# A change to a kernel

A Trainium2 kernel in raw Bass. Each change is traced through the code before it is run; then its result is given, and at the end why.

## The inputs

From the reference program:

~~~python
D_MODEL = 1024
BATCH = 1
SEQ = 512
DEPTH = 1
HEAD_DIM = 64
MIX_WIDTH = D_MODEL
RWKV_WIDTH = MIX_WIDTH // 2
FOX_WIDTH = MIX_WIDTH - RWKV_WIDTH
RWKV_HEADS = RWKV_WIDTH // HEAD_DIM
FOX_HEADS = FOX_WIDTH // HEAD_DIM
DECAY_LORA = 64
AAA_LORA = 64
GATE_LORA = 128
RWKV_IN = 3 * RWKV_WIDTH + DECAY_LORA + AAA_LORA + GATE_LORA
FOX_IN = 3 * FOX_WIDTH + FOX_HEADS
IN_WIDTH = RWKV_IN + FOX_IN
RWKV_SPLITS = [RWKV_WIDTH, 2 * RWKV_WIDTH, 3 * RWKV_WIDTH,
               3 * RWKV_WIDTH + DECAY_LORA, 3 * RWKV_WIDTH + DECAY_LORA + AAA_LORA]
FOX_SPLITS = [FOX_WIDTH, 2 * FOX_WIDTH, 3 * FOX_WIDTH]
Q_BLOCK = 128
N_EXPERTS = 32
TOP_K = 4
D_FF = D_MODEL
MOE_BLOCK = 128
SWIGLU_ALPHA = 1.702
SWIGLU_LIMIT = 7.0
RMS_EPS = 1e-5
RWKV_GN_EPS = 64e-5
kernel_name = "hymba_rwkv7_fox_moe_layer"
_drawn_inputs = setup_inputs
def setup_inputs(seed: int = 0) -> dict:
    key = jax.random.key(seed)
    ks = jax.random.split(key, 25)
    L = DEPTH
    f32 = jnp.float32
    def nrm(k, shape, scale):
        return scale * jax.random.normal(k, shape, f32)
    return {
        "x": jax.random.normal(ks[0], (BATCH, SEQ, D_MODEL), f32),
        "attn_norm_g": 1.0 + nrm(ks[1], (L, D_MODEL), 0.02),
        "w_in": nrm(ks[2], (L, D_MODEL, IN_WIDTH), D_MODEL ** -0.5),
        "rwkv_mu": jax.random.uniform(ks[3], (L, RWKV_IN), f32),
        "rwkv_w0": jax.random.uniform(ks[4], (L, RWKV_WIDTH), f32, -6.0, -0.5),
        "rwkv_w_up": nrm(ks[5], (L, DECAY_LORA, RWKV_WIDTH), 0.5 * DECAY_LORA ** -0.5),
        "rwkv_a0": nrm(ks[6], (L, RWKV_WIDTH), 0.5),
        "rwkv_a_up": nrm(ks[7], (L, AAA_LORA, RWKV_WIDTH), AAA_LORA ** -0.5),
        "rwkv_g_up": nrm(ks[8], (L, GATE_LORA, RWKV_WIDTH), GATE_LORA ** -0.5),
        "rwkv_k_k": 0.85 + nrm(ks[9], (L, RWKV_WIDTH), 0.02),
        "rwkv_k_a": 1.0 + nrm(ks[10], (L, RWKV_WIDTH), 0.02),
        "rwkv_r_k": nrm(ks[11], (L, RWKV_HEADS, HEAD_DIM), 0.1),
        "rwkv_ln_w": 1.0 + nrm(ks[12], (L, RWKV_WIDTH), 0.02),
        "rwkv_ln_b": nrm(ks[13], (L, RWKV_WIDTH), 0.01),
        "fox_f_bias": jax.random.uniform(ks[14], (L, FOX_HEADS), f32, 1.0, 4.0),
        "fox_out_g": 1.0 + nrm(ks[15], (L, FOX_WIDTH), 0.02),
        "w_out": nrm(ks[16], (L, MIX_WIDTH, D_MODEL), MIX_WIDTH ** -0.5),
        "ffn_norm_g": 1.0 + nrm(ks[17], (L, D_MODEL), 0.02),
        "router_w": nrm(ks[18], (L, D_MODEL, N_EXPERTS), D_MODEL ** -0.5),
        "router_b": nrm(ks[19], (L, N_EXPERTS), 0.01),
        "expert_w1": nrm(ks[20], (L, N_EXPERTS, D_MODEL, 2 * D_FF), D_MODEL ** -0.5),
        "expert_b1": nrm(ks[21], (L, N_EXPERTS, 2 * D_FF), 0.01),
        "expert_w2": nrm(ks[22], (L, N_EXPERTS, D_FF, D_MODEL), D_FF ** -0.5),
        "expert_b2": nrm(ks[23], (L, N_EXPERTS, D_MODEL), 0.01),
        "final_norm_g": 1.0 + nrm(ks[24], (D_MODEL,), 0.02),
    }
def setup_inputs(seed=0):
    import zlib
    import numpy as np
    out = dict(_drawn_inputs(seed))
    spreads = {}
    factors = {'rwkv_w_up': 2.772,
     'rwkv_k_k': 3.683,
     'rwkv_ln_w': 3.328,
     'rwkv_ln_b': 6.506,
     'expert_b1': 8.0,
     'expert_b2': 8.0,
     'final_norm_g': 2.852}
    for name, (base, spread) in spreads.items():
        noise = np.random.default_rng([zlib.crc32(name.encode()), seed]).standard_normal(out[name].shape)
        drawn = base * np.exp(spread * noise) if base else spread * noise
        out[name] = __import__('jax').numpy.asarray(drawn.astype(out[name].dtype))
    for name, factor in factors.items():
        out[name] = (out[name] * factor).astype(out[name].dtype)
    return out
~~~

## The kernel

This version passes the check below. Parts that the changes do not touch are left out, as marked.

~~~python
import concourse.bass as bass
from concourse import mybir
from contextlib import ExitStack
import math
def hymba_layer(nc, x, attn_norm_g, w_in, mu, w0, w_up, a0, a_up, g_up, k_k, k_a, r_k, ln_w, ln_b,
                f_bias, out_g, w_out, ffn_norm_g, router_w, router_b, w1, b1, w2, b2, final_norm_g, out):
    f32 = mybir.dt.float32
    f32r = mybir.dt.float32r
    bf16 = mybir.dt.bfloat16
    i32 = mybir.dt.int32
    u32 = mybir.dt.uint32
    ALU = mybir.AluOpType
    ACT = mybir.ActivationFunctionType
    AX = mybir.AxisListType.X
    P = 128
    T, D = x.shape[1], x.shape[2]
    TT, KT = T // P, D // P
    H, N = r_k.shape[1], r_k.shape[2]
    HW = H * N
    JT = HW // P
# ... lines 21 to 28 left out
    NS = 96
# ... lines 30 to 37 left out
    UNITS = W1U + W2U
# ... lines 39 to 47 left out
    DB = 1 << LOW
    ND = C // DB
    RMS_EPS, GN_EPS = 1e-5, 64e-5
    SPARE = P
# ... lines 52 to 54 left out
    h2_rows = nc.dram_tensor("h2_rows", [T + SPARE, D], f32).ap()
    x_sum = nc.dram_tensor("x_sum", [T + SPARE, D], f32).ap()
    ctx = ExitStack()
    with ctx:
        end_of = {}
        def sb(name, shape, dt=f32):
            tensor = ctx.enter_context(nc.sbuf_tensor(name, shape, dt))
            end_of[name] = nc.sbuf_base
            return tensor
        def rounded(name, owner, owner_words, first_word, shape):
            return nc.alloc_sbuf_tensor_at(name, shape, f32r, offset=end_of[owner] - 4 * (owner_words - first_word))
        def sem(name):
            return ctx.enter_context(nc.semaphore(name))
# ... lines 68 to 74 left out
        def region(t2d, off, size):
            return t2d[:, off:off + size]
# ... lines 77 to 119 left out
        KAR = per_chunk(*(region(m, 0, H * 2 * C).rearrange("p (h t) -> p h t", h=H) for m in (qkf, CTf)))
        BR = per_chunk(*(region(m, o, H * C).rearrange("p (h t) -> p h t", h=H) for m, o in ((qkf, 2 * H * C), (Lf, 0))))
        MV = per_chunk(region(qkf, 3 * H * C + HW, HW), region(Lf, H * C + HW, HW))
# ... lines 123 to 126 left out
        U = per_chunk(region(fv2, TT * HW + 2 * HW, HW), region(XTf, HW, HW))
        sbf = shiftbuf[:, :, :].rearrange("p b t -> p (b t)")
# ... lines 129 to 143 left out
        xg = region(ARf, 0, 2 * D).rearrange("p (b d) -> p b d", b=2)
        act = region(ARf, 2 * D, FT * P)
        glu_t = [region(ARf, 3 * D + p * CW, CW) for p in range(2)]
        lin_t = [region(sbf, p * CW, CW) for p in range(2)]
# ... lines 148 to 161 left out
        onehot = region(BKf, 0, TT * TOPK * E).rearrange("p (t k e) -> p t k e", t=TT, e=E)
        slotk = region(BKf, CW, TT * TOPK * E).rearrange("p (t k e) -> p t k e", t=TT, e=E)
# ... lines 164 to 170 stand in the diff
        biasrows = region(ARf, 0, 2 * CW)
        VR = {}
# ... lines 173 to 196 left out
        stepm = sb("stepm", [P, OFF + T])
# ... lines 198 to 216 left out
        fst = sb("fst", [P, H])
# ... lines 218 to 220 left out
        gst = sb("gst", [P, 3, H])
        iotaE = sb("iotaE", [P, E])
        iotaO = sb("iotaO", [P, NOVF])
        lane = sb("lane", [P, 2])
        iotaS = sb("iotaS", [P, NS])
# ... lines 226 to 230 left out
        tokid = sb("tokid", [P, TT], i32)
# ... lines 232 to 235 left out
        Msel = sb("Msel", [P, TT, E], bf16)
# ... lines 237 to 241 left out
        pos = sb("pos", [P, TT, E])
        fox_rms_of = pos[:, 0, :].rearrange("p (t h) -> p t h", t=TT)
# ... lines 244 to 247 left out
        ovf_row = sb("ovf_row", [NS, E])
        ovf_at = sb("ovf_at", [NS, E], i32)
# ... lines 250 to 255 stand in the diff
        gates_of = tok_gate[:, :, :, :].bitcast(f32)[:, :, :, 1]
        all_gates = sb("all_gates", [P, TT, 3, E])
# ... lines 258 to 263 left out
        idx = sb("idx", [NS, 2], i32)
# ... lines 265 to 334 left out
        h2_stored = [sem(f"h2_stored{t}") for t in range(TT)]
        idx_copied = sem("idx_copied")
# ... lines 337 to 348 left out
        ovf_diag_ready = sem("ovf_diag_ready")
        ovf_full = sem("ovf_full")
# ... lines 351 to 357 stand in the diff
        waited = sem("waited")
        xg_loaded = [sem(f"xg_loaded{q}") for q in range(2)]
# ... lines 360 to 366 left out
        xt_full = sem("xt_full")
        x_hi_ready = sem("x_hi_ready")
# ... lines 369 to 380 left out
        store_done = [sem(f"store_done{q}") for q in range(2)]
# ... lines 382 to 391 left out
        for tt in range(TT):
# ... lines 393 to 435 left out
        def prepare(tt):
            tokens = [("vt", tt), ("bt", tt), ("kt", tt)]
            masked = [("KAR", tt, g, jj) for jj in range(2) for g in range(2)] + [("BR", tt, g) for g in range(2)]
            return [("kt", tt)] if tt == 0 else tokens + masked
        def between(a, b):
            st, taken = [], 0
            for n, stage in enumerate(a):
                st.append(stage)
                while taken * len(a) < (n + 1) * len(b) and taken < len(b):
                    st.append(b[taken])
                    taken += 1
                if stage[0] == "fox":
                    st.append(("foxT", stage[1]))
            return st
        fox_stages = [("fox", i) for i in range(FOX_STEPS)]
        rwkv_stages = [("KAR", 0, g, 0) for g in range(2)] + [("fvT", JT - 1), ("fox", 0)] + [("KAR", 0, g, 1) for g in range(2)] + [("foxT", 0)] \
            + [("fox", 1)] + [("BR", 0, g) for g in range(2)] + [("foxT", 1)] + [("fox", 2)] + [("vt", 0), ("bt", 0)] + [("foxT", 2)] \
            + [("fox", 3), ("foxT", 3)]
        rwkv_stages += between(fox_stages[FOX_ALONE:], by_halves((0, 1)))
        recurrence = between(inversion((2, 3)),
# ... lines 456 to 473 stand in the diff
        def inside(tt, half):
            return {(2, 0): 0, (3, 0): 1, (3, 1): 2}.get((tt, half))
        nth_of = {0: 0, 1: 0, "r": 0, "p": 0}
        for st in rwkv_stages:
# ... lines 478 to 492 left out
            elif kind == "foT":
                put(st, 6 + tt % 2)
            elif kind == "Yfrom":
                put(("Y", tt), 7)
            elif kind in ("U", "state", "yT"):
                put(st, 6)
            elif kind in ("vt", "bt", "kt", "KAR", "BR", "MV") and tt < 3:
                put(st, 4 + nth_of["p"] % (4 if tt == 0 and kind in ("KAR", "BR") else 2))
                nth_of["p"] += 1
            elif kind not in ("Y", "x0", "frms", "fscale"):
                put(st, nth_of["r"] % 6)
                nth_of["r"] += 1
        def filled(eng, *name):
            b, n = plan[name]
            eng.wait_ge(bank_full[b], n + 1)
        def emptied(eng, *name):
            b, n = plan[name]
            eng.wait_ge(bank_free[b], n + 1)
        def free_of(name):
            return bank_free[plan[name][0]]
        def wait_lo(eng, i, n):
            eng.wait_ge(lo_ready, i * (2 * UNITS) + (n + 1 + RAW))
        def wait_used(eng, i, n):
            eng.wait_ge(unit_used, i * (2 * UNITS) + (n + 1 + HI))
# ... lines 517 to 529 left out
        def _(sp):
# ... lines 531 to 541 left out
            at = 0
            for src in (attn_norm_g, mu, w0, a0, k_k, k_a, None, out_g, ffn_norm_g):
                v = r_k[0].rearrange("h n -> (h n)") if src is None else src[0]
                n = v.shape[0] // P
                sp.dma_start(vec_rows[at:at + n, :], v.rearrange("(j p) -> j p", p=P)).then_inc(vec_in, 16)
# ... lines 547 to 558 left out
            def write_blocks(j):
                sp.wait_ge(scm_ready, j + 1)
                for k in range(ND):
                    at = slice(k * DB, (k + 1) * DB)
                    sp.dma_start(diag_in[j, k].rearrange("m r c -> r m c"), L_all[at, j, :, at]).then_inc(diag_written[j // 2], 16)
# ... lines 564 to 567 left out
            def write_inverses(f):
# ... lines 569 to 574 left out
                for k in range(ND):
                    at = slice(k * DB, (k + 1) * DB)
# ... lines 577 to 606 left out
            for r in range(FIRST):
                sp.sem_inc(raw_loaded[r], 16)
            for k in range(RAW - 2):
                load_w1(sp, 0, k, FIRST + k)
            for tt in range(TT):
# ... lines 612 to 618 left out
                sp.dma_start(h2_rows[tt * P:(tt + 1) * P, :], h2row[:, tt, :]).then_inc(h2_stored[tt], 16)
            for tt in range(TT):
                sp.wait_ge(h2_stored[tt], 16)
            sp.wait_ge(xt_full, 2)
# ... lines 623 to 655 left out
            for q in range(2):
                sp.wait_ge(store_done[q], npairs * 16 + 16)
# ... lines 658 to 665 left out
        def _(pool):
            steps = [0]
            def step(ins):
                steps[0] += 1
                ins.then_inc(pool_step, 1)
                pool.wait_ge(pool_step, steps[0])
# ... lines 672 to 678 left out
            pool.sem_inc(consts_ready, 1)
# ... lines 680 to 683 left out
            pool.sem_inc(consts_ready, 1)
# ... lines 685 to 716 left out
            pool.sem_inc(consts_ready, 1)
            step(nc.gpsimd.iota(iotaEi[:, :], pattern=[[1, E]], base=0, channel_multiplier=0))
            step(nc.gpsimd.iota(iotaOi[:, :], pattern=[[1, NOVF]], base=0, channel_multiplier=0))
            step(nc.gpsimd.iota(tokid[:, :], pattern=[[P, TT]], base=0, channel_multiplier=1))
            step(nc.gpsimd.iota(iotaSi[:, :], pattern=[[1, NS]], base=1, channel_multiplier=0))
            step(nc.gpsimd.tensor_copy(iotaS[:, :], iotaSi[:, :]))
            step(nc.gpsimd.tensor_copy(ones_b[:, :], stepm[:, OFF + P:OFF + 2 * P]))
            step(nc.gpsimd.tensor_copy(ahead_b[:, :], stepm[:, OFF - 1:OFF - 1 + P]))
            step(nc.gpsimd.tensor_copy(iotaE[:, :], iotaEi[:, :]))
# ... lines 726 to 731 stand in the diff
            step(nc.gpsimd.iota(zero_i[:, :, 0], pattern=[[0, E]], base=T, channel_multiplier=1))
            step(nc.gpsimd.tensor_copy(tok_gate[:, :, :, 0], tokid[:, :].unsqueeze(2).to_broadcast([P, TT, TOPK])))
            pool.sem_inc(consts_ready, 1)
# ... lines 735 to 737 left out
            for q, rows in enumerate((h2_rows, x_sum)):
                pool.dma_start(rows[T:T + SPARE, :], zrow).then_inc(store_done[q], 16)
# ... lines 740 to 744 left out
            def substitute(f, s):
# ... lines 746 to 750 left out
                if s == 1:
                    pool.sem_inc(diag_inverted[f], 1)
# ... lines 753 to 759 left out
            def scale_y(tt):
# ... lines 761 to 771 left out
                step(nc.gpsimd.tensor_tensor(Yq, Yq, lnb[:, :], ALU.add))
                step(nc.gpsimd.tensor_tensor(Yc, Yc, Yq, ALU.add))
# ... lines 774 to 776 left out
            for st in rwkv_stages:
# ... lines 778 to 794 left out
                if kind == "yT" and tt >= 2:
                    scale_y(tt)
                if st in (("KAR", 1, 0, 0), ("KAR", 2, 0, 0)):
                    scale_y(tt - 1)
            filled(pool, "Y", TT - 1)
# ... lines 800 to 805 stand in the diff
                        slot_tokens, bass.IndirectOffsetOnAxis(ap=sloti[:, tt, k:k + 1], axis=0),
                        tok_gate[:, tt, k, :], None).then_inc(tokens_stored, 16)
            pool.wait_ge(tokens_stored, 16 * TT * TOPK)
# ... lines 809 to 820 stand in the diff
                pool.indirect_dma_start(xg[0:NS, q, :], None, h2_rows,
                                        bass.IndirectOffsetOnAxis(ap=idx[:, q:q + 1], axis=0))\
                    .then_inc(xg_loaded[q], 16)
            def add_rows(i, q, b, first=False):
                if first and q == 0:
                    pool.wait_ge(b2_in, 16 * TT)
                    pool.wait_ge(store_done[0], 16)
                nc.gpsimd.tensor_copy(idy[:, q:q + 1], idx_all[:, bass.ds(b, 1), 0]).then_inc(idy_copied, 1)
                pool.wait_ge(idy_copied, b + 2)
                pool.wait_ge(y_scaled, b + 2)
                pool.wait_ge(store_done[1 - q], i * 16 + 16 * q)
                pool.sem_inc(waited, 1)
# ... lines 833 to 841 stand in the diff
                pool.wait_ge(sums_started[tt], 16)
                pool.wait_ge(b2_taken, tt + 1)
                pool.dma_start(x_sum[tt * P:(tt + 1) * P, :], b2_rows[tt], accum_op=ALU.add).then_inc(b2_in, 16)
            add_rows(1, 0, 0, True)
            gather(4, 0)
            add_rows(1, 1, 1)
            def overflow_tokens(j, q, counted):
                nc.gpsimd.tensor_copy(ovf_col[:, q:q + 1], ovf_at[:, bass.ds(j, 1)]).then_inc(ovf_offset, 1)
                pool.wait_ge(ovf_offset, counted)
                pool.sem_inc(waited, 1)
                pool.indirect_dma_start(ovf_pair[:, q, :], None, slot_tokens,
                                        bass.IndirectOffsetOnAxis(ap=ovf_col[:, q:q + 1], axis=0)).then_inc(ovf_in, 16)
                pool.wait_ge(ovf_in, counted * 16)
                nc.gpsimd.tensor_copy(idx_all[:, bass.ds(j + E, 1), :], ovf_pair[:, q:q + 1, :]).then_inc(ovf_placed, 1)
                pool.wait_ge(ovf_placed, counted)
                pool.sem_inc(waited, 1)
            pool.wait_ge(tables_ready, 1)
            with pool.Fori(2, E // 2) as i:
                for q in range(2):
                    gather(i * 2 + (q + 1), 1 - q)
# ... lines 862 to 867 left out
            with pool.Fori(E // 2, NB // 2) as i:
                with pool.If(i < npairs):
                    for q in range(2):
                        gather(i * 2 + (q + 1), 1 - q)
# ... lines 872 to 876 left out
        def fox_out_T(act, qb):
# ... lines 878 to 880 left out
            ins.then_inc(free_of(("foT", qb)), 1)
        @block.scalar
        def _(act):
            steps = [0]
            def step(ins):
                steps[0] += 1
                ins.then_inc(act_step, 1)
                act.wait_ge(act_step, steps[0])
# ... lines 889 to 918 left out
            def v_transposed(j):
                filled(act, "fvT", j)
                if j == 0:
                    for q in range(2):
                        act.wait_ge(store_done[q], 16)
                    act.wait_ge(zeros_stored, 16 * (EXTRA + 1))
                nc.scalar.copy(foxv[:, :, j * P:(j + 1) * P], bank[plan[("fvT", j)][0]][:, :].rearrange("p (t c) -> p t c", t=TT))\
                    .then_inc(free_of(("fvT", j)), 1)
            def bonus_out(j):
                filled(act, "bonus", j)
                nc.scalar.copy(bonus[:, :, 2 * j:2 * j + 2], bank[plan[("bonus", j)][0]][:, 0:2 * TT].rearrange("p (t g) -> p t g", g=2))\
                    .then_inc(free_of(("bonus", j)), 1)
            act.wait_ge(vec_ready, 1)
            nth = 0
            for i, m in enumerate(U_ORDER):
# ... lines 934 to 937 left out
                if m < 14:
                    if nth >= 2:
                        act.wait_ge(mixed, nth - 1)
                    nc.scalar.copy(shiftbuf[:, nth % 2, 1:T + 1], src).then_inc(free_of(("u", m)), 1)
                    nth += 1
                elif m < 18:
                    nc.scalar.mul(fqk[:, 0, m - 14, :], src, float(N) ** -0.5).then_inc(free_of(("u", m)), 1)
                elif m < 22:
                    nc.scalar.copy(fqk[:, 1, m - 18, :], src).then_inc(free_of(("u", m)), 1)
                else:
# ... lines 948 to 951 left out
                    nc.scalar.copy(shiftbuf[:, m % 2, 1:T + 1], src).then_inc(free_of(("u", m)), 1)
                if m == 13:
# ... lines 954 to 956 left out
                    act.sem_inc(lora_ready, 1)
# ... lines 958 to 963 left out
                if m == 3:
                    act.wait_ge(consts_ready, 3)
                    for j in range(JT):
                        for nm, dst, bias in (("z", decay_s, "w0"), ("a", aT, "a0")):
                            filled(act, nm, j)
                            nc.scalar.activation(dst[:, j, :], bank[plan[(nm, j)][0]][:, :], ACT.Sigmoid,
                                                 bias=vec(bias, j)).then_inc(free_of((nm, j)), 1)
                if m == 11:
                    for tt in range(TT):
                        filled(act, "g", tt)
                        nc.scalar.copy(G[:, tt, :], bank[plan[("g", tt)][0]][:, :]).then_inc(free_of(("g", tt)), 1)
# ... lines 975 to 996 left out
            def exponentials(i):
# ... lines 998 to 1002 left out
                nc.scalar.activation(fP[:, i % 2, 0:keys], bank[i % 2][:, 0:keys], ACT.Exp, bias=nmx[:, i:i + 1],
                                     accum_out=rsum[:, i:i + 1]).then_inc(free_of(("S", qb, h)), 1)
# ... lines 1005 to 1010 left out
            def move(name, dst, src):
                filled(act, *name)
                nc.scalar.copy(dst, src).then_inc(free_of(name), 1)
# ... lines 1014 to 1024 left out
            for st in rwkv_stages:
# ... lines 1026 to 1054 left out
                elif kind == "o":
                    if st == ("o", TT - 1, 1):
                        filled(act, "o", TT - 1, 0)
                        act.sem_inc(hi_ready, FIRST)
# ... lines 1059 to 1101 left out
            def x_high(b):
                act.wait_ge(xt_full, b + 2)
                nc.scalar.copy(slots_of(x_hi), turned).then_inc(x_hi_ready, 1)
            def x_high_first():
                act.wait_ge(first_half_turned, 1)
                nc.scalar.copy(slots_of(x_hi)[:, 0], first_turned[:, 0]).then_inc(first_half_hi, 1)
                act.wait_ge(xt_full, 2)
# ... lines 1109 to 1112 left out
            def scale_rows(q, b, stores, i, n_after, src=y_banks):
                act.wait_ge(store_done[q], stores * 16)
                wait_used(act, i, n_after)
                nc.scalar.mul(ob[0:NS, q, :].rearrange("p (h f) -> p h f", h=2), src,
                              slot_gates[:, bass.ds(b, 1)]).then_inc(y_scaled, 1)
# ... lines 1118 to 1121 left out
            def block_work(i, q, last=False):
# ... lines 1123 to 1134 left out
                if not last:
                    x_high(b + 1)
            x_high_first()
            for k in range(2, W1U):
                high_part(0, FIRST + k)
            act.wait_ge(gates_set, TT)
# ... lines 1141 to 1148 stand in the diff
                if tt < TT - 1:
                    act.wait_ge(sums_started[tt + 1], 16)
# ... lines 1151 to 1165 left out
            x_high(2)
# ... lines 1167 to 1201 left out
        def _(pe):
            def begin(*name):
                b, n = plan[name]
                if n > 0:
                    pe.wait_ge(bank_free[b], n)
                return bank[b]
            def end(ins, *name):
                ins.then_inc(bank_full[plan[name][0]], 1)
            pe.sem_inc(unit_used, HI + FIRST)
# ... lines 1211 to 1338 left out
            def token_tile_T(st, src):
                ps = begin(*st)
                for j in range(JT):
                    ins = nc.tensor.transpose(ps[:, j * P:(j + 1) * P], src(j), ident[:, :])
                end(ins, *st)
            def positions(tt):
                ps = begin("pos", tt)
                pe.wait_ge(sel_ready, tt + 1)
                for t2 in range(tt):
                    nc.tensor.matmul(ps[:, 0:E], ones_b[:, :], Msel[:, t2, :], start=(t2 == 0), stop=False, skip_group_check=True)
                ins = nc.tensor.matmul(ps[:, 0:E], ahead_b[:, :], Msel[:, tt, :], start=(tt == 0), stop=True, skip_group_check=True)
                if tt == TT - 1:
                    for t2 in range(TT):
                        ins = nc.tensor.matmul(ps[:, E:2 * E], ones_b[:, :], Msel[:, t2, :], start=False, stop=(t2 == TT - 1),
                                               skip_group_check=True)
                end(ins, "pos", tt)
            def first_tokens(tt):
                if tt == 0:
                    for b in range(6, 8):
                        pe.wait_ge(bank_free[b], uses[b])
                    pe.sem_inc(xt_full, 1)
                if tt < TT - 1:
# ... lines 1361 to 1367 stand in the diff
                                           skip_group_check=True)
                    if tt == TT - 1 and k == KT // 2 - 1:
                        ins.then_inc(first_half_turned, 1)
                if tt == TT - 1:
                    ins.then_inc(xt_full, 1)
# ... lines 1373 to 1378 left out
            for st in rwkv_stages:
# ... lines 1380 to 1389 left out
                if kind == "foT":
                    fo_transposes(tt)
                    continue
                if kind == "X0":
                    ps = begin(*st)
# ... lines 1395 to 1484 left out
                elif kind == "state":
# ... lines 1486 to 1493 left out
                    end(ins, *st)
                elif kind == "Y":
                    emptied(pe, "U", tt)
                    pe.wait_ge(scores_masked, 6 * tt + 6)
                    for h in range(H):
                        hv = slice(h * N, (h + 1) * N)
                        ins = nc.tensor.matmul(bank[7][:, hv], BR[tt][:, h, :], U[tt][:, hv], start=False, stop=True,
                                               skip_group_check=True)
                    end(ins, *st)
                elif kind == "yT":
                    ps = begin(*st)
# ... lines 1505 to 1507 left out
                    end(ins, *st)
                elif kind == "o":
                    if st == ("o", 0, 0):
                        for qb in range(TT):
                            emptied(pe, "foT", qb)
                    if tt == 0:
                        pe.wait_ge(w_out_loaded[st[2]], 16)
                    emptied(pe, "yT", tt)
                    ps = begin(*st)
# ... lines 1517 to 1520 left out
                                               start=(k == 0), stop=(k == KT - 1))
                    end(ins, *st)
# ... lines 1523 to 1528 stand in the diff
                    emptied(pe, "o", tt, st[2])
                    ps = begin(*st)
# ... lines 1531 to 1533 left out
                    end(ins, *st)
                elif kind == "lg":
                    pe.wait_ge(rw_ready, 1)
                    emptied(pe, "h2T", tt, 0)
                    ps = begin(*st)
# ... lines 1539 to 1543 left out
                    end(ins, *st)
# ... lines 1545 to 1561 left out
            def x_transposes(b, q, n):
                pe.wait_ge(xg_loaded[q], n * 16 + 16 * q)
                for k in range(KT):
                    ins = nc.tensor.transpose(bank[k // 4][:, (k % 4) * NS:(k % 4 + 1) * NS],
                                              xg[0:NS, q, k * P:(k + 1) * P], ident[0:NS, 0:NS])
                ins.then_inc(xt_full, 1)
# ... lines 1568 to 1599 left out
            def block_work(i, q, overflow=False, last=False):
# ... lines 1601 to 1604 left out
                for k in range(W1U):
# ... lines 1606 to 1615 left out
                    if k == 5:
                        pe.wait_ge(a_lo_ready, b)
                        if not last:
                            x_transposes(b + 1, 1 - q, i + q)
# ... lines 1620 to 1628 left out
            pe.wait_ge(first_half_hi, 1)
            pe.wait_ge(first_half_lo, 1)
            for k in range(W1U):
# ... lines 1632 to 1638 stand in the diff
                pe.wait_ge(hid_free, 1)
                for k in range(W1U):
                    if k == 4:
                        pe.wait_ge(hid_free, 2)
# ... lines 1643 to 1649 stand in the diff
                    if k == 5:
                        pe.wait_ge(a_lo_ready, 1)
                        x_transposes(2, 0, 1)
# ... lines 1653 to 1677 left out
            x_transposes(E, 0, E // 2)
# ... lines 1679 to 1696 left out
        def _(dve):
            steps = [0]
            def step(ins):
                steps[0] += 1
                ins.then_inc(dve_step, 1)
                dve.wait_ge(dve_step, steps[0])
# ... lines 1703 to 1722 left out
            def take_transposed(name, tt, half):
                filled(dve, name, tt, half)
                b = plan[(name, tt, half)][0]
                nc.vector.tensor_copy(hT[:, half * 4:half * 4 + 4, turned_in(tt)],
                                      bank[b][:, :].rearrange("p (k t) -> p k t", k=4)).then_inc(free_of((name, tt, half)), 1)
            def split_transposed(tt):
                for half in range(2):
                    dve.wait_ge(h_hi_ready, 2 * tt + half + 1)
                    k = slice(half * 4, half * 4 + 4)
                    tensor_tensor(h_lo[:, k, tt * P:(tt + 1) * P],
                                  bank[plan[("hT", tt, half)][0]].rearrange("p (k t) -> p k t", k=4),
                                  h_hi[:, k, tt * P:(tt + 1) * P], ALU.subtract).then_inc(free_of(("hT", tt, half)), 1)
                    emptied(dve, "hT", tt, half)
                    dve.sem_inc(h_lo_ready, 1)
            dve.sem_inc(lo_ready, FIRST + RAW)
# ... lines 1738 to 1743 left out
            nc.vector.tensor_copy(vecT[:, 0:vrow], bank[0][:, 0:vrow]).then_inc(free_of(("vec",)), 1)
            emptied(dve, "vec")
            step(tensor_scalar(one_minus_ka, vec("ka"), -1.0, 1.0, ALU.mult, ALU.add))
            dve.sem_inc(vec_ready, 1)
# ... lines 1748 to 1754 left out
            def mix(nth, m):
# ... lines 1756 to 1764 left out
                nc.vector.scalar_tensor_tensor(dst, dst, vec("mu", m), cur, ALU.mult, ALU.add).then_inc(mixed, 1)
                dve.wait_ge(mixed, nth + 1)
            def take_squares(j):
                filled(dve, "ss", j)
                tensor_scalar(AR[:, j, :, 0:C], chunks_of(bank[plan[("ss", j)][0]][:, :]), 1e-24, None, ALU.max)\
                    .then_inc(free_of(("ss", j)), 1)
                emptied(dve, "ss", j)
                dve.sem_inc(kksum_ready, 1)
            rwkv_order = [m for m in U_ORDER if m < 14]
            for nth, m in enumerate(rwkv_order):
                mix(nth, m)
                if m == 0:
# ... lines 1777 to 1779 left out
                    tensor_scalar(fz[0], bank[plan[("ff",)][0]][0:H, :], fb[:, 0:1], None, ALU.add).then_inc(free_of(("ff",)), 1)
# ... lines 1781 to 1811 left out
            def take_lower(j):
                dve.wait_ge(elem_done, j + 1)
                for g in range(2):
                    filled(dve, "L", j, g)
                    tensor_tensor(L_all[:, j, g::2], bank[plan[("L", j, g)][0]].rearrange("p (q t) -> p q t", q=NC),
                                  maskSC[:, 0:C].unsqueeze(1).to_broadcast([P, NC, C]),
                                  ALU.mult).then_inc(free_of(("L", j, g)), 1)
                    emptied(dve, "L", j, g)
                dve.sem_inc(scm_ready, 1)
# ... lines 1821 to 1848 left out
            def fox_squares(qb):
# ... lines 1850 to 1855 left out
                nc.vector.tensor_reduce(fox_rms_of[:, qb, :], heads_of(fsq), AX, ALU.add).then_inc(fox_ms_ready, 1)
# ... lines 1857 to 1863 left out
            def y_scale(tt):
                dve.wait_ge(gn_std_ready, tt + 1)
                nc.vector.reciprocal(gst[:, 1, :], gst[:, 1, :]).then_inc(gn_rstd_ready, 1)
# ... lines 1867 to 1872 left out
            def fox_turn(i):
                if 1 <= i <= len(units):
# ... lines 1875 to 1878 left out
                    nc.vector.tensor_copy(fPT[:, (i - 1) % 2, 0:keys], bank[2][:, 0:keys])\
                        .then_inc(free_of(("PT", *units[i - 1])), 1)
# ... lines 1881 to 1888 left out
            def set_expert(q, e):
                nc.vector.tensor_copy(sel[:, q], expert_row[:, :, bass.ds(e, 1)].to_broadcast([P, 2, P]))\
                    .then_inc(sel_set, 1)
            def take_positions(tt):
                filled(dve, "pos", tt)
                ps = bank[plan[("pos", tt)][0]]
                if tt == TT - 1:
                    nc.vector.tensor_copy(cnt[:, :], ps[:, E:2 * E]).then_inc(dve_step, 1)
                    steps[0] += 1
# ... lines 1898 to 1904 stand in the diff
                dve.wait_ge(gates_ready, tt + 1)
                step(nc.vector.reciprocal(gsum[:, tt:tt + 1], gsum[:, tt:tt + 1]))
                step(nc.vector.tensor_reduce(slotf[:, tt, :], slotk[:, tt], AX, ALU.add))
                step(tensor_scalar(gates_of[:, tt, :], gate[:, tt, :], gsum[:, tt:tt + 1], None, ALU.mult))
                nc.vector.tensor_copy(sloti[:, tt, :], slotf[:, tt, :]).then_inc(slots_ready, 1)
            def dense_gates(tt):
                step(tensor_tensor(slotk[:, tt], onehot[:, tt], gates_of[:, tt].unsqueeze(2).to_broadcast([P, TOPK, E]), ALU.mult))
                step(nc.vector.tensor_reduce(all_gates[:, tt, 0, :], slotk[:, tt].rearrange("p k e -> p e k"), AX, ALU.add))
# ... lines 1913 to 1918 left out
            for c in range(2):
                step(tensor_tensor(expert_row[:, c, :], ident[:, 2 * c * E:(2 * c + 1) * E],
                                   ident[:, (2 * c + 1) * E:(2 * c + 2) * E], ALU.add))
            tensor_tensor(rw[:, :, :], rw[:, :, :], vec("g2").unsqueeze(2).to_broadcast([P, KT, E]), ALU.mult).then_inc(rw_ready, 1)
            for st in rwkv_stages:
# ... lines 1924 to 1927 left out
                if kind == "frms":
                    fox_squares(TT - 1)
                    continue
                if kind == "fscale":
# ... lines 1932 to 1942 left out
                if kind == "XT":
# ... lines 1944 to 1952 left out
                    ins.then_inc(free_of(st), 1)
                elif kind == "KAR":
# ... lines 1955 to 1958 left out
                    tensor_tensor(parity(KAR[tt][:, 4 * jj:4 * jj + 4, :], g), ps.rearrange("p (h t) -> p h t", h=2),
                                  maskSC[:, :].unsqueeze(1).to_broadcast([P, 2, 2 * C]), ALU.mult).then_inc(free_of(st), 1)
                    emptied(dve, *st)
                    dve.sem_inc(scores_masked, 1)
                    if st in (("KAR", 1, 0, 0), ("KAR", 2, 0, 0)):
                        y_scale(tt - 1)
                elif kind == "BR":
                    filled(dve, *st)
                    tensor_tensor(parity(BR[tt], st[2]), four(ps), maskSC[:, C:2 * C].unsqueeze(1).to_broadcast([P, 4, C]),
                                  ALU.mult).then_inc(free_of(st), 1)
                    emptied(dve, *st)
                    dve.sem_inc(scores_masked, 1)
                elif kind == "U":
                    filled(dve, *st)
                    tensor_scalar(U[tt], ps, -1.0, None, ALU.mult).then_inc(free_of(st), 1)
                elif kind == "state":
                    filled(dve, *st)
                    dve.wait_ge(state_ready, tt + 1)
                    tensor_tensor(STt, STc, ps[:, 0:JT * N].rearrange("p (j v) -> p j v", j=JT), ALU.add)\
                        .then_inc(free_of(st), 1)
# ... lines 1979 to 1984 left out
                elif kind == "Y":
# ... lines 1986 to 1992 left out
                    tensor_tensor(yc, y, per_head(mean), ALU.subtract).then_inc(free_of(st), 1)
                    emptied(dve, *st)
                    step(tensor_tensor(yq, yc, yc, ALU.mult))
                    nc.vector.tensor_reduce(var, yq, AX, ALU.add).then_inc(gn_var_ready, 1)
                    if tt >= 2:
                        y_scale(tt)
                elif kind == "o":
# ... lines 2000 to 2002 left out
                    tensor_tensor(o, o, ps, ALU.add).then_inc(free_of(st), 1)
                    if st == ("o", TT - 1, 1):
# ... lines 2005 to 2008 left out
                        dve.sem_inc(gain_ready, 1)
                        take_slots(TT - 2)
                    if st == ("o", 2, 0):
                        dve.wait_ge(bias_in, 16 * 10)
                        tensor_scalar(biasrows[:, 1:2 * CW:2], biasrows[:, 1:2 * CW:2], 1.0, None, ALU.add)\
# ... lines 2014 to 2034 left out
                            low_part_of(0, FIRST)
                elif kind == "pos":
# ... lines 2037 to 2042 stand in the diff
                    filled(dve, *st)
                    nc.vector.scalar_tensor_tensor(lg[:, tt, :], ps[:, 0:E], ss[:, tt:tt + 1], rb[:, :], ALU.mult, ALU.add)\
                        .then_inc(free_of(st), 1)
# ... lines 2046 to 2050 left out
                    step(tensor_tensor(onehot[:, tt], iotaE[:, :].unsqueeze(1).to_broadcast([P, TOPK, E]),
                                       i8f[:, tt, 0:TOPK].unsqueeze(2).to_broadcast([P, TOPK, E]), ALU.is_equal))
                    with nc.allow_low_precision(reason="zeros and ones"):
                        nc.vector.tensor_reduce(Msel[:, tt, :], onehot[:, tt].rearrange("p k e -> p e k"), AX, ALU.add)\
# ... lines 2055 to 2057 left out
            def x_low(b):
                dve.wait_ge(x_hi_ready, b + 1)
                tensor_tensor(slots_of(x_lo), turned, slots_of(x_hi), ALU.subtract).then_inc(x_lo_ready, 1)
# ... lines 2061 to 2096 left out
            def overflow_blocks():
# ... lines 2098 to 2102 left out
                step(tensor_scalar(full, ovf_end[0:E, :], lane[0:E, 0:1], None, ALU.is_le))
                step(tensor_tensor(blocks_full, full, extra[0:E, :], ALU.mult))
                step(nc.vector.tensor_reduce(ovf_of[:, :], ahead_of[:, :, :], AX, ALU.add))
                chunk, expert = ovf_of[:, 1:2], ovf_of[:, 0:1]
                step(tensor_scalar(chunk, chunk, -1.0, lane[0:E, 0:1], ALU.mult, ALU.add))
                step(tensor_scalar(chunk, chunk, 1.0, float(EXTRA), ALU.add, ALU.min))
                step(tensor_scalar(expert, expert, float(E - 1), None, ALU.min))
                step(tensor_scalar(ovf_diag[:, 0, :], ident[0:E, 0:E], chunk, None, ALU.mult))
                tensor_scalar(ovf_diag[:, 1, :], ident[0:E, 0:E], expert, None, ALU.mult).then_inc(ovf_diag_ready, 1)
            def overflow_tables():
# ... lines 2113 to 2115 left out
                step(tensor_scalar(ovf_row[:, :], ps[0:NS, 0:E], float(NS * E), lane[0:NS, 1:2], ALU.mult, ALU.add))
                step(tensor_tensor(ovf_row[:, :], ovf_row[:, :], ps[0:NS, E:2 * E], ALU.add))
# ... lines 2118 to 2120 left out
                step(nc.vector.tensor_reduce(pairs_f[:, 0:1], pair_no, AX, ALU.add))
                step(tensor_scalar(pairs_f[:, 1:2], pairs_f[:, 0:1], float(E // 2), None, ALU.add))
                step(nc.vector.tensor_copy(pairs_i[:, :], pairs_f[:, 1:2]))
                dve.sem_inc(tables_ready, 1)
# ... lines 2125 to 2127 left out
            for k in range(1, W1U):
                low_part_of(0, FIRST + k)
                if k == 3:
                    for tt in range(TT):
                        dense_gates(tt)
            wait_used(dve, 0, FIRST + 3)
# ... lines 2134 to 2142 stand in the diff
                    dve.wait_ge(gatesT_split, 1)
                    lo = gatesT[2 * E:3 * E, :]
                    tensor_tensor(lo, bank[6][2 * E:3 * E, :], lo, ALU.subtract).then_inc(gatesT_split, 1)
# ... lines 2146 to 2154 left out
            x_low(2)
# ... lines 2156 to 2166 left out
            x_low(E)
# ... lines 2168 to 2216 left out
~~~

## The check

Each version is built for the chip and then run in the instruction-level simulator with its race detector on. The run must end, and the outputs must be finite and agree with the reference within bounds. A version can fail by a data race, a semaphore race, a deadlock, NaN or inf, wrong values, a read of memory that it has not written, or a refusal by the build. The simulator fills memory that was never written with NaN and refuses most reads of bytes that still belong to an earlier tile.

## Change 1, to the kernel above

~~~diff
--- before.py
+++ after.py
@@ -164,7 +164,7 @@
         gatesT = rounded("gatesT", "BK", BW, 2 * CW, [3 * E, T])
         b2r = rounded("b2r", "xs", TT * D, 0, [3 * E, D])
         b2_rows = [xs[:, 1, :], xs[:, 2, :], xs[:, 3, :], region(hTf, 2048, D)]
-        slot0 = region(sbf, 0, TT * NS).rearrange("p (t s) -> p t s", t=TT)
+        slot0, slot1 = (region(sbf, n * TT * NS, TT * NS).rearrange("p (t s) -> p t s", t=TT) for n in range(2))
         ob = region(hTf, 0, 2 * D).rearrange("p (b d) -> p b d", b=2)
         gfin = region(hTf, 2048, D)
         outb = [region(hTf, 3072, D), region(hTf, 0, D), region(hTf, D, D), region(ARf, 2 * D, D)]
@@ -250,6 +250,10 @@
         ovf_col = sb("ovf_col", [NS, 2], i32)
         ovf_pair = sb("ovf_pair", [NS, 2, 2], i32)
         pos0 = sb("pos0", [P, TT])
+        pos1 = gst[:, 2, 0:TT]
+        idx1_of = gst[0:NS, 2, TT:TT + 2]
+        spare_row = fst[:, 2:4]
+        id_and_one = sb("id_and_one", [P, TT, 2])
         extra = sb("extra", [P, E])
         slotf = sb("slotf", [P, TT, TOPK])
         tok_gate = sb("tok_gate", [P, TT, TOPK, 2], i32)
@@ -351,7 +355,7 @@
         ovf_offset = sem("ovf_offset")
         ovf_in = sem("ovf_in")
         ovf_placed = sem("ovf_placed")
-        slot0_ready = sem("slot0_ready")
+        slots01_ready = sem("slots01_ready")
         rw_ready = sem("rw_ready")
         y_scaled = sem("y_scaled")
         sum_in = [sem(f"sum_in{t}") for t in range(TT)]
@@ -456,18 +460,18 @@
                              prepare(0) + [("MV", 0), ("U", 0), ("Yfrom", 0), ("state", 0), ("Y", 0)]
                              + prepare(1) + [("MV", 1), ("U", 1), ("yT", 0), ("Yfrom", 1), ("state", 1), ("Y", 1)]
                              + prepare(2))
-        for at, st in ((2, ("frms", 0)), (15, ("fscale", 0)), (17, ("fscale", 1)), (19, ("foT", 0)), (21, ("fscale", 2)),
-                       (23, ("foT", 1)), (25, ("fscale", 3)), (27, ("foT", 2)), (30, ("foT", 3))):
+        for at, st in ((2, ("frms", 0)), (21, ("fscale", 0)), (24, ("fscale", 1)), (27, ("foT", 0)), (28, ("fscale", 2)),
+                       (31, ("foT", 1)), (32, ("fscale", 3)), (35, ("foT", 2)), (38, ("foT", 3))):
             recurrence.insert(at, st)
         assert recurrence.index(("Y", 0)) < recurrence.index(("foT", 0)) < recurrence.index(("foT", TT - 1)) < recurrence.index(("yT", 0))
         rwkv_stages += recurrence
-        rwkv_stages += [("MV", 2)] + between(prepare(3), [("U", 2), ("Yfrom", 2), ("state", 2), ("yT", 1), ("Y", 2)])
-        rwkv_stages += [("MV", 3), ("U", 3), ("o", 0, 0), ("Yfrom", 3), ("o", 0, 1), ("yT", 2), ("Y", 3),
+        rwkv_stages += [("MV", 2)] + between(prepare(3), [("U", 2), ("Yfrom", 2), ("state", 2), ("Y", 2), ("yT", 1)])
+        rwkv_stages += [("MV", 3), ("o", 0, 0), ("U", 3), ("Yfrom", 3), ("o", 0, 1), ("yT", 2), ("Y", 3),
                         ("o", 1, 0), ("h2T", 0, 0), ("h2T", 0, 1), ("o", 1, 1), ("lg", 0), ("yT", 3),
                         ("pos", 0), ("o", 2, 0), ("h2T", 1, 0), ("h2T", 1, 1), ("o", 2, 1), ("lg", 1),
                         ("h2T", 2, 0), ("h2T", 2, 1), ("pos", 1), ("o", 3, 0), ("lg", 2), ("h2T", 3, 0),
                         ("pos", 2), ("o", 3, 1), ("x0", 0), ("h2T", 3, 1), ("lg", 3), ("x0", 1),
-                        ("pos", 3), ("x0", 2), ("x0", 3)]
+                        ("pos", 3), ("x0", 2), ("index1", 0), ("x0", 3)]
         def turned_in(tt):
             t = tt % (TT - 1)
             return slice(t * P, (t + 1) * P)
@@ -726,6 +730,10 @@
             step(nc.gpsimd.tensor_copy(iotaO[:, :], iotaOi[:, :]))
             step(nc.gpsimd.tensor_copy(lane[:, 0:1], tokid[:, 0:1]))
             step(nc.gpsimd.tensor_tensor(lane[:, 1:2], lane[:, 0:1], iotaS[:, E - 1:E], ALU.mult))
+            step(nc.gpsimd.tensor_copy(id_and_one[:, :, 0], tokid[:, :]))
+            step(nc.gpsimd.memset(id_and_one[:, :, 1], 1.0))
+            step(nc.gpsimd.tensor_scalar(spare_row[:, 0:1], lane[:, 0:1], -1.0, -float(T), ALU.mult, ALU.add))
+            step(nc.gpsimd.tensor_scalar(spare_row[:, 1:2], lane[:, 0:1], float(T), None, ALU.add))
             step(nc.gpsimd.memset(dinv, 0.0))
             select(dinv, [[0, 2], [1, DB], [-1, DB]], ALU.not_equal, 1.0, 0, 0)
             step(nc.gpsimd.memset(zero_i, 0))
@@ -800,6 +808,15 @@
             pool.wait_ge(y_ready, TT)
             pool.wait_ge(zeros_stored, 16 * (EXTRA + 1))
             for tt in range(TT):
+                if tt == TT - 1:
+                    for t2 in range(TT):
+                        pool.wait_ge(h2_stored[t2], 16)
+                    for q in range(2):
+                        pool.wait_ge(store_done[q], 16)
+                    pool.wait_ge(idx_copied, 1)
+                    pool.sem_inc(waited, 1)
+                    pool.indirect_dma_start(xg[0:NS, 1, :], None, h2_rows,
+                                            bass.IndirectOffsetOnAxis(ap=idx[:, 1:2], axis=0)).then_inc(xg_loaded[1], 16)
                 pool.wait_ge(slots_ready, tt + 1)
                 for k in range(TOPK):
                     pool.indirect_dma_start(
@@ -809,12 +826,9 @@
             pool.dma_start(idx_all[:, 0:E, :], slot_tokens[0:NS * E, :].rearrange("(s e) a -> s e a", e=E)).then_inc(idx_in, 16)
             pool.wait_ge(bias_split, 3)
             pool.wait_ge(idx_in, 16)
-            for tt in range(TT):
-                pool.wait_ge(h2_stored[tt], 16)
-            def gather(b, q, reused=True):
-                if reused:
-                    pool.wait_ge(xt_full, b)
-                    pool.sem_inc(waited, 1)
+            def gather(b, q):
+                pool.wait_ge(xt_full, b)
+                pool.sem_inc(waited, 1)
                 nc.gpsimd.tensor_copy(idx[:, q:q + 1], idx_all[:, bass.ds(b, 1), 0]).then_inc(idx_copied, 1)
                 pool.wait_ge(idx_copied, b)
                 pool.sem_inc(waited, 1)
@@ -833,9 +847,6 @@
                 pool.indirect_dma_start(x_sum, bass.IndirectOffsetOnAxis(ap=idy[:, q:q + 1], axis=0),
                                         ob[0:NS, q, :], None, compute_op=ALU.add).then_inc(store_done[q], 16)
             pool.sem_inc(idy_copied, 1)
-            for q in range(2):
-                pool.wait_ge(store_done[q], 16)
-            gather(1, 1, False)
             gather(2, 0)
             gather(3, 1)
             for tt in range(TT):
@@ -1141,8 +1152,10 @@
             sigmoid(0, FIRST, 0, 0)
             for u in range(3):
                 high_part(0, UNITS + u)
+                if u == 1:
+                    wait_used(act, 0, UNITS - 1)
+                    x_high(1)
             sigmoid(0, FIRST, 0, 1)
-            x_high(1)
             act.sem_inc(y_scaled, 1)
             def take_b2(tt):
                 act.wait_ge(b2_full, tt + 1)
@@ -1361,7 +1374,7 @@
                     pe.wait_ge(hrow_ready, TT + tt + 1)
                 else:
                     pe.wait_ge(rows_scaled, 1)
-                pe.wait_ge(slot0_ready, tt + 1)
+                pe.wait_ge(slots01_ready, 2 * tt + 1)
                 for k in range(KT):
                     ins = nc.tensor.matmul(bank[6 + k // 4][:, (k % 4) * NS:(k % 4 + 1) * NS], h2row[:, tt, k * P:(k + 1) * P],
                                            slot0[:, tt, :], start=(tt == 0 and k % 4 == 0), stop=(tt == TT - 1),
@@ -1523,6 +1536,12 @@
                 elif kind == "pos":
                     if tt == TT - 1:
                         positions(tt)
+                elif kind == "index1":
+                    ps = begin(*st)
+                    pe.wait_ge(slots01_ready, 2 * TT)
+                    for t2 in range(TT):
+                        ins = nc.tensor.matmul(ps[0:NS, 0:2], slot1[:, t2, :], id_and_one[:, t2, :], start=(t2 == 0), stop=(t2 == TT - 1))
+                    end(ins, *st)
                 elif kind == "x0":
                     first_tokens(tt)
                 elif kind == "h2T":
@@ -1632,7 +1651,8 @@
                 if k == 2:
                     pe.wait_ge(x_lo_ready, 1)
                 w1_unit(0, FIRST + k, k, 0, True)
-            x_transposes(1, 1, 0)
+                if k == 6:
+                    x_transposes(1, 1, 0)
             def first_block():
                 pe.wait_ge(x_lo_ready, 2)
                 pe.wait_ge(sel_set, 2)
@@ -1643,7 +1663,7 @@
                     w1_unit(0, UNITS + k, k, 1)
                     if k == 0:
                         gate_transposes()
-                    if k == 1:
+                    if k == 2:
                         act_transposes(0)
                     if k in (3, 4, 5, 6):
                         b2_product(k - 3)
@@ -1898,7 +1918,9 @@
                 nc.vector.tensor_copy(pos[:, tt, :], ps[:, 0:E]).then_inc(free_of(("pos", tt)), 1)
                 emptied(dve, "pos", tt)
                 step(nc.vector.scalar_tensor_tensor(pos0[:, tt:tt + 1], pos[:, tt, 0:1], 1.0, Msel[:, tt, 0:1], ALU.add, ALU.mult))
-                tensor_scalar(slot0[:, tt, :], iotaS[:, :], pos0[:, tt:tt + 1], None, ALU.is_equal).then_inc(slot0_ready, 1)
+                tensor_scalar(slot0[:, tt, :], iotaS[:, :], pos0[:, tt:tt + 1], None, ALU.is_equal).then_inc(slots01_ready, 1)
+                step(nc.vector.scalar_tensor_tensor(pos1[:, tt:tt + 1], pos[:, tt, 1:2], 1.0, Msel[:, tt, 1:2], ALU.add, ALU.mult))
+                tensor_scalar(slot1[:, tt, :], iotaS[:, :], pos1[:, tt:tt + 1], None, ALU.is_equal).then_inc(slots01_ready, 1)
             def take_slots(tt):
                 step(nc.vector.scalar_tensor_tensor(slotm[:, tt, :], pos[:, tt, :], float(E), iotaE[:, :], ALU.mult, ALU.add))
                 step(tensor_tensor(slotk[:, tt], onehot[:, tt], slotm[:, tt].unsqueeze(1).to_broadcast([P, TOPK, E]), ALU.mult))
@@ -2037,6 +2059,13 @@
                     take_positions(tt)
                     if tt < TT - 2:
                         take_slots(tt)
+                elif kind == "index1":
+                    filled(dve, *st)
+                    nc.vector.tensor_copy(idx1_of, ps[0:NS, 0:2]).then_inc(free_of(st), 1)
+                    emptied(dve, *st)
+                    step(nc.vector.scalar_tensor_tensor(idx1_of[:, 0:1], idx1_of[:, 1:2], spare_row[0:NS, 0:1], idx1_of[:, 0:1],
+                                                        ALU.mult, ALU.add))
+                    tensor_scalar(idx[:, 1:2], idx1_of[:, 0:1], spare_row[0:NS, 1:2], None, ALU.add).then_inc(idx_copied, 1)
                 elif kind == "lg":
                     if tt < TT - 1:
                         root(tt, 1)
@@ -2134,9 +2163,9 @@
             swiglu(0, 0, True)
             for u in range(2):
                 low_part_of(0, UNITS + u)
+            x_low(1)
             wait_used(dve, 0, UNITS - 1)
             swiglu(0, 1, True)
-            x_low(1)
             for u in range(2, UNITS):
                 low_part_of(0, UNITS + u)
                 if u == 4:
~~~

### Trace

1. The diff, hunk by hunk.
- Hunk 1: `slot1` is added at `sbf[384:768]`, beside `slot0` at `[0:384]` (TT*NS = 4*96).
- Hunk 2: `pos1` is `gst[:,2,0:4]`, `idx1_of` is `gst[0:96,2,4:6]`, `spare_row` is `fst[:,2:4]`. `id_and_one` is a new [128,4,2] f32, 32 bytes a partition.
- Hunk 3: `slot0_ready` becomes `slots01_ready`.
- Hunk 4: the `fscale`/`foT` insertions move later, Y(2) goes before yT(1), o(0,0) before U(3), and `("index1",0)` is added before `("x0",3)`.
- Hunk 5: Pool fills `id_and_one` and `spare_row`.
- Hunks 6-8: the gather into `xg[:,1]` moves ahead of the last token stores; `gather(1, 1, False)` and its waits go.
- Hunk 9: Act's `x_high(1)` moves into the u loop behind a `wait_used`.
- Hunks 10-13: PE waits `2 * tt + 1`, runs the index matmul, transposes xg at k == 6, and runs `act_transposes(0)` at k == 2.
- Hunks 14-16: DVE writes `slot1`, forms the index, and moves `x_low(1)` up.

2. Index arithmetic. `iotaS` has base 1, so column s holds s+1. `pos1` is (pos+1)*Msel, zero for an unselected token, which matches no column. The matmul `slot1[:, t2, :]` by `id_and_one[:, t2, :]` gives [96,2]: token id and count.
Filled slot with id 300 on partition 5: spare_row is (-517, 517), and 300 - 517 + 517 = 300. Empty slot: 0 + 0 + 517, spare row T+5, inside the T+128 rows. The largest index is 512+95. All values are small integers. The arithmetic closes.

3. Is every new operand written first? Pool writes `lane[:, 0:1]` by a stepped copy before `spare_row` reads it. `id_and_one[:, :, 0]` and `[:, :, 1]` cover all eight words. These precede `pool.sem_inc(consts_ready, 1)` after the `tok_gate` copy, and `iotaS`, which DVE already reads, is in the same section. The DVE wait itself is omitted. PE reads `id_and_one` only after `pe.wait_ge(slots01_ready, 2 * TT)`, whose increments come from DVE after it used `iotaS`. All operands of the Pool writes are SBUF, and the index matmul takes fp32 from SBUF into PSUM. The DVE ops start at partition 0, so no quadrant pairing arises. The int32 output follows an f32 add, and VectorE converts on write.

4. `slots01_ready` counts. Tile tt adds two: slot0 makes 2tt+1, slot1 makes 2tt+2. `first_tokens(0)` waits 1, `first_tokens(2)` waits 5, `first_tokens(3)` waits 7, and index1 waits 8. All increments are DVE's. Between the two of one tile stands `step(... pos1 ...)`, which also completes pos1 before slot1 takes it as a scalar; the Trainium skill's Vector engine page reports such a read as stale with no semaphore between two consecutive ops. Counts close.

5. Does index1 deadlock? PE order is pos(3), x0(2), index1, x0(3). DVE runs `take_positions(3)` in its pos stage, giving 8, then waits `filled`. PE reaches index1 with nothing owed by a later DVE stage. `put(st, nth_of["r"] % 6)` puts it in banks 0-5, away from banks 6 and 7 where the x0 accumulation is open, so its start flag clears no bits there. `begin` waits for the bank's last user; `emptied(dve, *st)` completes the copy before `idx1_of` is read, and the following `step` orders the final add.

6. Semaphore `idx_copied`: DVE brings it to 1; Pool waits 1 before the early gather. Later `gather(2, 0)` increments and waits 2, `gather(3, 1)` waits 3. Could DVE's and Pool's increments race? Pool's first comes after its wait on 1, so they are ordered. `waited` receives one increment here, as `gather(1, 1, False)` gave. `xg_loaded[1]` becomes 16, which `x_transposes(1, 1, 0)` awaits (0*16 + 16*1).

7. Removed waits. The `h2_stored` loop and the `store_done` loop now stand before the early gather, with the same values, on the same Pool queue, so later gathers inherit them. Contents of `h2_rows`, spare rows included, have landed. What of `bias_split` >= 3, no longer before this gather? `biasrows` is `ARf[0:2*CW]`. The `onehot`/`slotk` offsets (0 and CW, each 512 long) and the two `lin_t` halves fit CW = 512, so `biasrows` is `ARf[0:1024]`, while `xg[:,1,:]` is `ARf[1024:2048]`. They do not meet. Plane 0 is first written by `gather(2, 0)`, still after the wait. Recurrence readers of AR end before o(3), on which the last h2 row depends.

8. Reuse of plane 1 and `idx[:,1]`: `gather(3, 1)` waits `xt_full` >= 3, that is x_transposes(1), which followed the DMA. `gather(2, 0)` waits 2, set by the end of x0(3). Closed.

9. Early transposes. At k == 6 PE overwrites banks 0 and 1. Their earlier evacuations precede `x_lo_ready` 1, awaited at k == 2, because x_low(0) follows DVE's stage loop and the act side is met through `x_hi_ready`. Block 0's tokens are in banks 6 and 7, so no live operand is lost. k goes to at least 6, given `if k in (3, 4, 5, 6)`.

10. `x_high(1)` overwrites `x_hi`. Is block 0 still reading it? `wait_used(act, 0, UNITS - 1)` waits for unit UNITS-1; the DVE's same wait before `swiglu(0, 1, True)` marks it as the last w1 unit of block 0. All earlier reads are then complete, x_low(0) included since PE needed `x_lo_ready` 1. `xt_full` reaches 3 at the transposes. Closed.

11. `x_low(1)` now precedes DVE's own `wait_used`. It waits `x_hi_ready` >= 2, which Act increments only after its `wait_used`, so overwriting `x_lo` is ordered transitively.
Cycle check: Act must finish high parts UNITS and UNITS+1 before x_high(1); DVE's low parts for those two come before x_low(1) as well. Act's wait needs only PE units up to UNITS-1, the xg gather and DVE's low parts to FIRST+7, all issued earlier. Then Act does UNITS+2, sigmoid 1; DVE does swiglu 1, freeing `hid_free` 2, needed at k == 4. No cycle in the printed lines.

12. `act_transposes(0)` at k == 2 needs unit UNITS+2's high part, done in the u loop, and its low part, first after swiglu(0,1). DVE's u == 2 precedes its gate work at u == 4. Nothing printed wants the transposes earlier than k == 5's `a_lo_ready`.

13. Schedule hunk. Y(0), all foT, yT(0) stay guarded by the assert. The second list has 30 entries with yT(0) at index 17; the insertion at 38 requires yT(0) to stand at 30 or later before insertions, hence an inversion of at least 22 stages. That length is omitted. Bank 7's Y accumulation from Yfrom(1) starts after yT(0), so foT in banks 6 and 7 does not cut into it. o(0,0) waits yT(0) and foT, both past; the loading of `w_out` is omitted. Y(2) before yT(1) uses banks 7 and 6 with no mutual wait visible.

14. Aliases. Do `gst[:,2]` and `fst[:,2:4]` have other users at that time? `gst[:,1]` is the reciprocal's row; any other users of plane 2 and of the `fst` columns would be in omitted lines. `pos1` is written after the last Y stage on DVE. `sbf[384:768]` overlaps `lin_t`, first written for block 0's swiglu, which follows PE units after index1. Not all residents of `sbf` are printed. Growth of 32 bytes is small, and the total cannot be formed.

15. Weighing. No printed line yields a fault. The riskiest new access is the early overwrite of `x_hi` and `x_lo`, closed by `wait_used(act, 0, UNITS - 1)` and `dve.wait_ge(x_hi_ready, b + 1)`. Residual doubt is the borrowed `fst`/`gst` columns and late foT against omitted aliases, which would show as a race or wrong values. The forecast is a pass.

Verdict before the run: it passes the check (chance of passing: 73 in 100).

### Result

The version passed the check. It also gave the right result on a Trainium2 chip.

## Why change 1 passed

A near version failed with a data race:

~~~text
RaceCondition: Single-core race (core 0)
WRITE(x_hi_55) without proper synchronization with prior op READ(x_hi_55) which is PE instruction #2160, but this WRITE is only synchronized with PE instructions through #2155.
Prior Instruction I-5585 :  PE Matmult out=[dt.float32@banks_set+2560:[[4096, 128], [1, 512]]] in=[dt.float32r@hi3_64_set+512:[[2048, 128], [1, 512]], dt.float32r@x_hi_55_set+768:[[1024, 128], [1, 128]]] start_tensor_calc=False stop_tensor_calc=False tile_size=(128, 128) tile_position=(0, 0) 
[cut]
~~~

From that version to this one:

~~~diff
--- before.py
+++ after.py
@@ -1151,7 +1151,9 @@
             act.wait_ge(gates_set, TT)
             sigmoid(0, FIRST, 0, 0)
-            x_high(1)
             for u in range(3):
                 high_part(0, UNITS + u)
+                if u == 1:
+                    wait_used(act, 0, UNITS - 1)
+                    x_high(1)
             sigmoid(0, FIRST, 0, 1)
             act.sem_inc(y_scaled, 1)
@@ -2160,7 +2162,7 @@
             wait_used(dve, 0, FIRST + 3)
             swiglu(0, 0, True)
-            x_low(1)
             for u in range(2):
                 low_part_of(0, UNITS + u)
+            x_low(1)
             wait_used(dve, 0, UNITS - 1)
             swiglu(0, 1, True)
~~~

The easiest place to break was the reuse of `x_hi` and `x_lo`. Before the change `x_transposes(1, 1, 0)` followed the whole `for k in range(W1U)` loop. `x_high(1)`'s wait, `act.wait_ge(xt_full, b + 2)`, that is 3, therefore also meant that PE had finished every block 0 matmul reading `x_hi`, since PE matmuls complete in program order.

The change moves the transposes to `if k == 6:`, after that trip's `w1_unit`. Any later trip still reads `x_hi` after `xt_full` reaches 3. The near version called `x_high(1)` straight after `sigmoid(0, FIRST, 0, 0)` with only that wait. Its message names the pair: a write of `x_hi` against the read by PE Matmult #2160, synchronized only through #2155. Likely #2155 is the last transpose, and #2160 belongs to a unit after it.

Here `wait_used(act, 0, UNITS - 1)` stands before `x_high(1)`, so the write waits for the last w1 unit of block 0, as step 10 reads `UNITS - 1`. `x_low(1)` inherits this through `dve.wait_ge(x_hi_ready, b + 1)`. The rule, from code and message, is that a semaphore orders only the PE work issued up to its increment. The new version passed the simulator and, in a separate run, the chip. The effect of its moved `x_low(1)` alone is not run.

The trace in hindsight. The forecast was right. Step 10 decided it, asking whether block 0 still reads `x_hi` and closing with `wait_used(act, 0, UNITS - 1)`; step 15 ranked that access as riskiest, which is exactly the near version's fault. Recounted: 30 entries with yT(0) at 17, an inversion of at least 22, `slots01_ready` of 8, a largest index of 607.

Among the steps resting on left-out lines: 3 (DVE's wait for `consts_ready`), 7 (the value of CW and the last readers of AR), 9 (where x_low(0) is called), 10 and 11 (that UNITS - 1 and FIRST+7 are block 0's last w1 unit), 13 (the inversion's length, `w_out` loading) and 14 (users of `fst`, `gst` and `sbf`). The pass settles the doubts on the late foT stages and borrowed columns for this checked run.

To carry over. When a PE increment that releases a buffer is moved earlier in a loop, list the PE reads of that buffer still issued after it, and check that the overwriting engine waits for the last of them.
